# A change to a kernel

A Trainium2 kernel in raw Bass. Each change is traced through the code before it is run; then its result is given, and at the end why.

## The inputs

From the reference program:

~~~python
D_MODEL = 1024
BATCH = 1
SEQ = 1024
DEPTH = 1
HEAD_DIM = 64
POOL_WINDOWS = (2, 4, 8, 16)
POOL_GROUP = 64
POOL_WIDTH = POOL_GROUP * len(POOL_WINDOWS)
ATTN_CONFIGS = ((128, 1), (512, 4), (2048, 16))
HEADS_PER_GROUP = 4
N_ATTN_HEADS = HEADS_PER_GROUP * len(ATTN_CONFIGS)
ATTN_WIDTH = N_ATTN_HEADS * HEAD_DIM
MIX_WIDTH = POOL_WIDTH + ATTN_WIDTH
IN_PROJ_WIDTH = POOL_WIDTH + 3 * ATTN_WIDTH
ATTN_BLOCK = 64
PEER_HEADS = 8
PEER_N_KEYS = 128
PEER_N_EXPERTS = PEER_N_KEYS * PEER_N_KEYS
PEER_HALF = 128
PEER_QUERY_DIM = 2 * PEER_HALF
PEER_TOPK = 16
PEER_CHUNK = 128
RMS_EPS = 1e-6
NEG_INF = -1e30
kernel_name = "hybrid_pool_dilated_alibi_peer_block"
_drawn_inputs = setup_inputs
def setup_inputs(seed: int = 0) -> dict:
    key = jax.random.key(seed)
    ks = jax.random.split(key, 12)
    f32 = jnp.float32
    x = jax.random.normal(ks[0], (BATCH, SEQ, D_MODEL), f32)
    g_mix = 1.0 + 0.02 * jax.random.normal(ks[1], (DEPTH, D_MODEL), f32)
    w_in = jax.random.normal(ks[2], (DEPTH, D_MODEL, IN_PROJ_WIDTH), f32) * D_MODEL ** -0.5
    w_pool = jax.random.normal(ks[3], (DEPTH, len(POOL_WINDOWS), POOL_GROUP, POOL_GROUP), f32) * POOL_GROUP ** -0.5
    pool_scale = 1.0 + 0.02 * jax.random.normal(ks[4], (DEPTH, POOL_WIDTH), f32)
    w_out = jax.random.normal(ks[5], (DEPTH, MIX_WIDTH, D_MODEL), f32) * MIX_WIDTH ** -0.5
    g_ffn = 1.0 + 0.02 * jax.random.normal(ks[6], (DEPTH, D_MODEL), f32)
    w_peer_q = jax.random.normal(ks[7], (DEPTH, D_MODEL, PEER_HEADS * PEER_QUERY_DIM), f32) * D_MODEL ** -0.5
    peer_subkeys = jax.random.normal(ks[8], (DEPTH, PEER_HEADS, 2, PEER_N_KEYS, PEER_HALF), f32) * PEER_HALF ** -0.5
    peer_u = jax.random.normal(ks[9], (DEPTH, PEER_N_EXPERTS, D_MODEL), f32) * D_MODEL ** -0.5
    peer_v = jax.random.normal(ks[10], (DEPTH, PEER_N_EXPERTS, D_MODEL), f32) * PEER_HEADS ** -0.5
    g_final = 1.0 + 0.02 * jax.random.normal(ks[11], (D_MODEL,), f32)
    return {"x": x, "g_mix": g_mix, "w_in": w_in, "w_pool": w_pool, "pool_scale": pool_scale,
            "w_out": w_out, "g_ffn": g_ffn, "w_peer_q": w_peer_q, "peer_subkeys": peer_subkeys,
            "peer_u": peer_u, "peer_v": peer_v, "g_final": g_final}
def setup_inputs(seed=0):
    import zlib
    import numpy as np
    out = dict(_drawn_inputs(seed))
    spreads = {}
    factors = {'g_mix': 3.025, 'pool_scale': 9.841, 'g_final': 7.991, 'g_ffn': 8.0}
    for name, (base, spread) in spreads.items():
        noise = np.random.default_rng([zlib.crc32(name.encode()), seed]).standard_normal(out[name].shape)
        drawn = base * np.exp(spread * noise) if base else spread * noise
        out[name] = __import__('jax').numpy.asarray(drawn.astype(out[name].dtype))
    for name, factor in factors.items():
        out[name] = (out[name] * factor).astype(out[name].dtype)
    return out
~~~

## The kernel

This version passes the check below. Parts that the changes do not touch are left out, as marked.

~~~python
import concourse.bass as bass
from concourse import mybir
from contextlib import ExitStack
F32 = mybir.dt.float32
F32R = mybir.dt.float32r
U32 = mybir.dt.uint32
ALU = mybir.AluOpType
ACT = mybir.ActivationFunctionType
AX = mybir.AxisListType
P = 128
D = 1024
S = 1024
KC = D // P
NT = S // P
HALF = 512
DH = 64
GROUPS = 3
DIL = (1, 4, 16)
NRES = DIL
SPAN = 64
EPS = 1e-6
PH = 8
TOP = 16
NK = 128
FAR = 3.0e38
IN_PIECES = 2 + 6 * GROUPS
OUT_PIECES = KC
Q_PIECES = 2 * PH
# ... lines 29 to 31 left out
DT = NT - 1
DS = DT * P
MH = DS // 2
HT = (4, DT - 4)
TW = 32
STRIPS = DS // TW
BODIES = NK // 2
GR = 4
U_STEPS = P // GR
A_BODIES = 16
EXP_BODY = 14
A2_BODIES = U_STEPS - STRIPS
B0 = A_BODIES + A2_BODIES
C0 = B0 + STRIPS
V_STEPS1 = BODIES - C0
NG2 = NK // 8
assert U_STEPS - V_STEPS1 == NG2
VJ = 4
QT = S // 4
WO_EARLY = 3
UNITS = 16
def v_tiles(g):
    if g == 2:
        return [(r * SPAN, SPAN) for r in range(NRES[2])]
    length = S // NRES[g]
    out = []
    for r in range(NRES[g]):
        for x in range(length // P + 1):
            lo, hi = max(x * P - SPAN, 0), min(x * P + SPAN, length)
            out.append((r * length + lo, hi - lo))
    return out
def window(g, b):
    if g == 2:
        return b * P, 0, P, [(b, P)]
    per = S // NRES[g] // P
    r, x = b // per, b % per
    lo = SPAN if x == 0 else 0
    hi = 2 * P - SPAN if x == per - 1 else 2 * P
    return b * P - SPAN + lo, lo, hi - lo, [(r * (per + 1) + x, P - lo), (r * (per + 1) + x + 1, hi - P)]
def by_residue(ap, g, r0, nr, l0, nl):
    n = NRES[g]
    return ap.rearrange("p (l r) -> p r l", r=n)[:, r0:r0 + nr, l0:l0 + nl]
def build(nc, x, g_mix, w_in, w_pool, pool_scale, w_out, g_ffn, w_q, subkeys, u, u_rows, v, g_final,
          ident_c, iota_c, bias01_c, bias2_c, sel_c, edge_c, inv_c, out):
    ctx = ExitStack()
    with ctx:
        base = (nc.sbuf_base + 63) // 64 * 64
        def at(name, kb, shape, dt=F32):
            return nc.alloc_sbuf_tensor_at(name, shape, dt, offset=base + int(kb * 1024))
        def sem(name):
            return ctx.enter_context(nc.semaphore(name))
# ... lines 83 to 92 left out
        iota = at("iota", 124.5, [P, P])
# ... lines 94 to 111 left out
        PADW = S + 16
# ... lines 113 to 128 left out
        pos = at("pos", 202, [P, 2, PH, TOP], U32)
        posf = at("posf", 203, [P, 2, PH, TOP])
        top2 = at("top2", 204, [P, PH, TOP])
        gsum = at("gsum", 204.5, [P, 2, NT, PH])
        act_st = at("act_st", 64, [P, 2, DS])
        route = at("route", 72, [P, 3, NT, P])
        oneh = at("oneh", 84, [P, 2, 2, 4, P])
        strip_r = at("strip_r", 92, [P, 2, 3, TW])
        g_st = at("g_st", 138, [P, 2, NK, TW])
        route_t = at("route_t", 170, [P, 3, DS])
        rows = at("rows", 182, [P, GR, D])
        ya = at("ya", 198, [P, D])
        ids = at("ids", 205, [P, P], U32)
        uh = at("uh", 205.5, [P, P])
        ids4 = at("ids4", 206, [P, GR], U32)
        uh4 = at("uh4", 206.125, [P, GR])
        w4 = at("w4", 206.25, [P, GR])
        v_raw = [at(f"v_raw{s}", base, [P, VJ, D]) for s, base in enumerate((138, 0))]
        a_raw = [at(f"a_raw{s}", base, [P, VJ, HALF]) for s, base in enumerate((154, 16))]
        g_raw = [at(f"g_raw{s}", base, [P, HALF // TW, VJ * TW]) for s, base in enumerate((162, 24))]
        v_hi = at("v_hi", 32, [P, VJ, D], F32R)
        v_lo = at("v_lo", 48, [P, VJ, D], F32R)
        a_hi = at("a_hi", 96, [P, VJ, HALF], F32R)
        a_lo = at("a_lo", 104, [P, VJ, HALF], F32R)
        prod = at("prod", 112, [P, 2, HALF])
        zero = at("zero", 94, [P, HALF], F32R)
        y = at("y", 64, [P, DT, D])
        yo = at("yo", 182, [P, 4, D])
        bank = [ctx.enter_context(nc.psum_tensor(f"bank{k}", [P, HALF], F32)) for k in range(8)]
        act_d = nc.dram_tensor("act_d", [NK, P, DS], F32).ap()
        g_d = nc.dram_tensor("g_d", [STRIPS, P, NK, TW], F32).ap()
        x1_d = nc.dram_tensor("x1_d", [NT, P, D], F32).ap()
        cst_in = sem("cst_in")
        bias_in = sem("bias_in")
# ... lines 163 to 206 left out
        route_done = sem("route_done")
        m1_done = sem("m1_done")
        act_done = sem("act_done")
        act_out = [sem("act_out0"), sem("act_out1")]
        rt_done = sem("rt_done")
        rt_ev = sem("rt_ev")
        oh_cp = sem("oh_cp")
        oh_done = sem("oh_done")
        gp_done = sem("gp_done")
        gs_done = sem("gs_done")
        g_out = [sem("g_out0"), sem("g_out1")]
        ids_done = sem("ids_done")
        ids_cp = sem("ids_cp")
        row_in = [sem(f"row_in{r}") for r in range(GR)]
        row_used = sem("row_used")
        uh_cp = sem("uh_cp")
        uh_act = sem("uh_act")
        uh_gate = sem("uh_gate")
        w4_cp = sem("w4_cp")
        ya_in = sem("ya_in")
        v_in = [sem("v_in0"), sem("v_in1")]
        a_in = [sem("a_in0"), sem("a_in1")]
        g_in = [sem("g_in0"), sem("g_in1")]
        y_in = sem("y_in")
        z_set = sem("z_set")
# ... lines 232 to 243 left out
        v_rows = v.rearrange("j i d -> (j i) d")
        out_t = out.rearrange("a (t p) d -> (a t) p d", p=P)
        x_t = x.rearrange("a (t p) d -> (a t) p d", p=P)
        def bcast_row(row):
            return bass.AP(tensor=row.tensor, offset=row.offset, ap=[[0, P]] + [list(a) for a in row.ap[-1:]])
        PIECE_BANKS = [2, 4]
# ... lines 250 to 253 left out
        PJ_G = [PIECE_BANKS[2 + 6 * g + 5] for g in range(GROUPS)]
        PJ_IN = PIECE_BANKS[-1]
        for _ in range(Q_PIECES):
            PIECE_BANKS.append(PIECE_BANKS[-1] + 2)
        PJ_ALL = PIECE_BANKS[-1]
        def parts_by(g, k):
            n = 8 + len(v_tiles(g))
            m = n * (k + 2) // UNITS
            return 8 if m > 8 > n * (k + 1) // UNITS else min(m, n)
        FINAL = [*range(HT[0]), DT, *range(HT[0], DT)]
        AL_LESS, AL_ALL = 4, 12
        def score_bank(n):
            return 0 if n >= (GROUPS - 1) * UNITS and n % 2 else 4
        def stat_place(kind, g):
            return (2 + kind, g * QT) if g < GROUPS - 1 else (5, kind * QT)
        LO_BANKS = 2 * NT
        @block.sync
        def _(sp):
# ... lines 272 to 281 left out
            def load_piece(n, src):
                if n >= 2:
                    sp.wait_ge(lo_done, n - 1)
                sp.dma_start(w_raw[:, n % 2, :], src).then_inc(raw_in[n % 2], 16)
# ... lines 286 to 314 left out
            def first_half(it, last=False):
                for s in range(2):
                    if not last:
                        sp.wait_ge(lo_done, it * 2 + (W_U0 + s + 1))
                        sp.dma_start(w_raw[:, s, :], u_d[it * 2 + (2 + s)]).then_inc(raw_in[s], 16)
                    sp.wait_ge(act_done, it * 4 + (2 * s + 2))
                    sp.dma_start(act_d[it * 2 + s], act_st[:, s, :]).then_inc(act_out[s], 16)
# ... lines 322 to 324 left out
            sp.wait_ge(route_done, 1)
            sp.dma_start(ya[:, :], x1_d[DT]).then_inc(ya_in, 16)
            with sp.Fori(0, STRIPS // 2) as it:
                for s2 in range(2):
# ... lines 329 to 331 left out
            def load_v(it, s):
                sp.dma_start(v_raw[s][:, :, :], v[bass.ds(it * (2 * VJ) + VJ * s, VJ), :, :]
                             .rearrange("j p d -> p j d")).then_inc(v_in[s], 16)
            def load_a(hf, it, s):
                t0, n = hf * HALF, HT[hf] * P
                sp.dma_start(a_raw[s][:, :, 0:n],
                             act_d[bass.ds(it * (2 * VJ) + VJ * s, VJ), :, t0:t0 + n]
                             .rearrange("j p t -> p j t")).then_inc(a_in[s], 16)
            def load_g(hf, it, s):
                t0, n = hf * HALF, HT[hf] * P
                sp.dma_start(g_raw[s][:, 0:n // TW, :],
                             g_d[t0 // TW:(t0 + n) // TW, :, bass.ds(it * (2 * VJ) + VJ * s, VJ), :]
                             .rearrange("b p j t -> p b (j t)")).then_inc(g_in[s], 16)
            def loads(hf, it, s):
                load_v(it, s)
                load_a(hf, it, s)
                load_g(hf, it, s)
            for s in range(2):
                sp.wait_ge(g_out[s], 16 * STRIPS // 2)
                sp.wait_ge(act_out[s], 16 * VJ // 2)
            for k in range(3):
# ... lines 353 to 365 left out
            def free_raw(hf, it, s):
                sp.wait_ge(vl_done, it * (2 * VJ) + (hf * NK + VJ * s - VJ))
                sp.wait_ge(pd_done, it * (2 * VJ) + (hf * NK + VJ * s - VJ))
            for hf in range(2):
                for s in range(2):
                    if hf:
                        free_raw(hf, 0, s)
                    if hf or s:
                        loads(hf, 0, s)
                if hf == 0:
                    sp.dma_start(y[:, 0:DT, :], x1_d[0:DT].rearrange("t p d -> p t d")).then_inc(y_in, 16)
                with sp.Fori(1, NG2) as it:
                    for s in range(2):
                        free_raw(hf, it, s)
                        loads(hf, it, s)
            for n, i in enumerate(FINAL):
                sp.wait_ge(yo_done, n + 1)
                sp.dma_start(out_t[i], yo[:, n % 4, :]).then_inc(y_out[n % 4], 16)
            for k in range(4):
                sp.wait_ge(y_out[k], 16 * NT // 4)
        @block.gpsimd
        def _(pool):
            def lower(n, dst, hi):
                pool.wait_ge(hi_done, n + 1)
                nc.gpsimd.tensor_tensor(dst, w_raw[:, n % 2, :], hi, ALU.subtract).then_inc(lo_done, 1)
            for n in range(IN_PIECES):
                lower(n, w_lo[:, n % 2, :], w_hi[:, n % 2, :])
            for n in range(OUT_PIECES):
                lower(W_OUT0 + n, wo[n][:, 1, :], wo[n][:, 0, :])
            for n in range(Q_PIECES):
                lower(W_Q0 + n, w_lo[:, n % 2, :], w_hi[:, n % 2, :])
            def lower_u(it, s):
                pool.wait_ge(hi_done, it * 2 + (W_U0 + s + 1))
                nc.gpsimd.tensor_tensor(w_lo[:, s, :], w_raw[:, s, :], w_hi[:, s, :],
                                        ALU.subtract).then_inc(lo_done, 1)
            def next_ids(it, step0, first=False):
                if first:
                    pool.wait_ge(ids_done, 1)
                else:
                    pool.wait_ge(row_used, it * GR + GR * step0)
                nc.gpsimd.tensor_copy(ids4[:, :], ids[:, bass.ds(it * GR, GR)]).then_inc(ids_cp, 1)
                pool.wait_ge(ids_cp, it + (step0 + 1))
            def gather(table):
                for r in range(GR):
                    nc.gpsimd.indirect_dma_start(rows[:, r, :], None, table,
                                                 bass.IndirectOffsetOnAxis(ids4[:, r:r + 1], 0)).then_inc(row_in[r], 16)
            with pool.Fori(0, A_BODIES) as it:
                for s in range(2):
                    lower_u(it, s)
            next_ids(0, 0, first=True)
            lower_u(A_BODIES, 0)
            gather(u_rows)
            lower_u(A_BODIES, 1)
            with pool.Fori(1, U_STEPS) as it:
                next_ids(it, 0)
                lower_u(it + A_BODIES, 0)
                gather(u_rows)
                lower_u(it + A_BODIES, 1)
            with pool.Fori(0, V_STEPS1) as it:
                next_ids(it, U_STEPS)
                lower_u(it + C0, 0)
                gather(v_rows)
                lower_u(it + C0, 1)
            for hf in range(2):
                with pool.Fori(0, NG2) as it:
                    for s in range(2):
                        for j in range(VJ):
                            fetch = hf == 0 and s == 0 and j == 1
                            if fetch:
                                next_ids(it + V_STEPS1, U_STEPS)
                            pool.wait_ge(vh_done, it * (2 * VJ) + (hf * NK + VJ * s + j + 1))
                            nc.gpsimd.tensor_tensor(v_lo[:, j, :], v_raw[s][:, j, :], v_hi[:, j, :],
                                                    ALU.subtract).then_inc(vl_done, 1)
                            if fetch:
                                gather(v_rows)
        @block.scalar
        def _(act):
            def upper(n, dst):
                act.wait_ge(raw_in[n % 2], 16 * (n // 2 + 1))
                nc.scalar.activation(dst, w_raw[:, n % 2, :], ACT.Copy).then_inc(hi_done, 1)
            def upper_slot(n, m):
                if m >= 2:
                    act.wait_ge(pj_done, PIECE_BANKS[m - 2])
                upper(n, w_hi[:, n % 2, :])
            def norm_stats(k, i):
                norm_squares(k, i)
                norm_root(k, i)
            def norm_squares(k, i):
                if k * NT + i:
                    act.wait_ge(ss_done, k * NT + i)
                nc.scalar.activation(squares[:, :], xs[:, i, :], ACT.Square,
                                     accum_out=ss[:, k, i:i + 1]).then_inc(ss_done, 1)
            def norm_root(k, i):
                act.wait_ge(rs_done, 2 * (k * NT + i) + 1)
                nc.scalar.activation(std[:, k, i:i + 1], rstd[:, k, i:i + 1], ACT.Sqrt).then_inc(std_done, 1)
            def norm_upper(k, i):
                for c in range(2):
                    n = k * LO_BANKS + 2 * i + c
                    act.wait_ge(xt_done, n + 1)
                    nc.scalar.activation(h_hi[:, 4 * c:4 * c + 4, i * P:(i + 1) * P],
                                         bank[(4 if k else 0) + (2 * i + c) % 4][:, :]
                                         .rearrange("p (k t) -> p k t", k=4), ACT.Copy).then_inc(hh_done, 1)
# ... lines 468 to 481 left out
            def take(dst, src_of, scale=1.0):
                n = pj[0]
                act.wait_ge(pj_done, n + 1)
                nc.scalar.activation(dst, src_of(bank[n % 4]), ACT.Copy, scale=scale).then_inc(pj_free, 1)
                pj[0] = n + 1
# ... lines 487 to 539 left out
            for k in range(UNITS):
                exps(GROUPS - 1, k)
                if k in (2, 3, 5, 6):
                    n = (2, 3, 5, 6).index(k)
                    act.wait_ge(pool_ev, 4)
                    cols = slice(n % 2 * HALF, (n % 2 + 1) * HALF)
                    nc.scalar.activation(h_hi[:, n // 2, cols], pmix[:, n // 2, cols], ACT.Copy).then_inc(mx_hi, 1)
                if k in (4, 8, 12):
                    if k == 4:
# ... lines 549 to 557 left out
            for n in range(4 * GROUPS):
                act.wait_ge(bc_mul, n + 1)
                cols = slice(n % 2 * HALF, (n % 2 + 1) * HALF)
                nc.scalar.activation(h_hi[:, 2 + n // 2, cols], ot[:, n // 2, cols], ACT.Copy).then_inc(mx_hi, 1)
            act.wait_ge(bc_done, 4 * GROUPS)
            upper_slot(W_Q0, IN_PIECES)
# ... lines 564 to 570 left out
            def take_query(hp):
                if hp >= 2:
                    act.wait_ge(sc_done, 2 * (hp - 1))
                if hp == 0:
                    act.wait_ge(op_done, 2 * NT)
                for hf in range(2):
                    take(q2[:, hp % 2, hf * HALF:(hf + 1) * HALF], lambda b: b[:, :])
# ... lines 578 to 581 left out
            def chunk(it, s, first, ahead):
                if not first:
                    act.wait_ge(act_out[s], it * 16)
                for hf in range(2):
                    act.wait_ge(m1_done, it * 4 + (2 * s + hf + 1))
                    nc.scalar.activation(act_st[:, s, hf * MH:(hf + 1) * MH], bank[2 * s + hf][:, 0:MH],
                                         ACT.Gelu).then_inc(act_done, 1)
                if ahead:
                    act.wait_ge(raw_in[s], it * 16 + 16 * (W_U0 // 2 + 2))
                    nc.scalar.activation(w_hi[:, s, :], w_raw[:, s, :], ACT.Copy).then_inc(hi_done, 1)
# ... lines 592 to 601 left out
            def strip(it, s2, first):
                if not first:
                    act.wait_ge(g_out[s2], it * 16)
                for s in range(2):
                    for q in range(4):
                        n = 4 * s + q
                        act.wait_ge(gp_done, it * 16 + (8 * s2 + n + 1))
                        nc.scalar.activation(g_st[:, s2, :, 4 * n:4 * n + 4],
                                             bank[4 + n % 2][:, :].rearrange("p (t j) -> p j t", t=4),
                                             ACT.Copy).then_inc(gs_done, 1)
                    chunk(it * 2 + (B0 + s2), s, False, True)
            strip(0, 0, True)
            strip(0, 1, True)
            with act.Fori(1, STRIPS // 2) as it:
                for s2 in range(2):
                    strip(it, s2, False)
            act.wait_ge(uh_cp, U_STEPS)
            nc.scalar.activation(uh[:, :], uh[:, :], ACT.Gelu).then_inc(uh_act, 1)
            with act.Fori(C0, BODIES - 1) as it:
                for s in range(2):
                    chunk(it, s, False, True)
            for s in range(2):
                chunk(BODIES - 1, s, False, False)
            def upper_v(hf, it, s, j, first):
                n = hf * NK + VJ * s + j
                if j == 0:
                    act.wait_ge(v_in[s], it * 16 + (hf * 8 * (NK // VJ) + 16))
                if not first:
                    act.wait_ge(m2_done, it * (2 * VJ) + (n - VJ + 1))
                nc.scalar.activation(v_hi[:, j, :], v_raw[s][:, j, :], ACT.Copy).then_inc(vh_done, 1)
                act.wait_ge(pd_done, it * (2 * VJ) + (n + 1))
                n = HT[hf] * P
                nc.scalar.activation(a_hi[:, j, 0:n], prod[:, j % 2, 0:n], ACT.Copy).then_inc(ah_done, 1)
# ... lines 635 to 643 left out
            def final_squares(n):
                i = FINAL[n]
                if i < DT:
                    act.wait_ge(y_done, 2 * (i + 1))
                if n >= 4:
                    act.wait_ge(y_out[n % 4], 16 * (n // 4))
                nc.scalar.activation(yo[:, n % 4, :], y[:, i, :] if i < DT else ya[:, :], ACT.Square,
                                     accum_out=ss[:, 2, n:n + 1]).then_inc(ss_done, 1)
# ... lines 652 to 660 left out
        def _(dve):
            V = nc.vector
            def norm_scale(k, i, src, dst, done):
                n = k * NT + i
                dve.wait_ge(ss_done, n + 1)
                V.tensor_scalar(rstd[:, k, i:i + 1], ss[:, k, i:i + 1], 1.0 / D, EPS, ALU.mult,
                                ALU.add).then_inc(rs_done, 1)
                dve.wait_ge(std_done, n + 1)
                V.reciprocal(rstd[:, k, i:i + 1], std[:, k, i:i + 1]).then_inc(rs_done, 1)
                dve.wait_ge(rs_done, 2 * n + 2)
                if k < 2 and n >= 2:
                    dve.wait_ge(xt_done, 2 * (n - 1))
                V.scalar_tensor_tensor(out=dst, in0=src, scalar=rstd[:, k, i:i + 1], in1=gain[:, :],
                                       op0=ALU.mult, op1=ALU.mult).then_inc(done, 1)
            def norm_lower(k, i):
                for c in range(2):
                    n = k * LO_BANKS + 2 * i + c
                    dve.wait_ge(hh_done, n + 1)
                    cols = slice(i * P, (i + 1) * P)
                    V.tensor_tensor(h_lo[:, 4 * c:4 * c + 4, cols],
                                    bank[(4 if k else 0) + (2 * i + c) % 4][:, :].rearrange("p (k t) -> p k t", k=4),
                                    h_hi[:, 4 * c:4 * c + 4, cols], ALU.subtract).then_inc(hl_done, 1)
            dve.wait_ge(gain_in, 16)
            for i in range(NT):
# ... lines 685 to 690 left out
            st = [0]
            def step(ins, sem_=pool_st, count=st):
                ins.then_inc(sem_, 1)
                count[0] += 1
                dve.wait_ge(sem_, count[0])
# ... lines 696 to 714 left out
            for c in range(2):
                for hf in range(2):
                    n = 2 * c + hf
                    dve.wait_ge(pool_mm, n + 1)
                    V.tensor_scalar(pmix[:, c, hf * HALF:(hf + 1) * HALF], bank[6 + n % 2][:, :],
                                    pscale[:, c:c + 1], None, ALU.mult).then_inc(pool_ev, 1)
            def scores(g, k):
                n = g * UNITS + k
                c, b = k // NT, k % NT
                _, lo, w, _ = window(g, b)
                dve.wait_ge(qk_done, n + 1)
                if n >= 2:
                    dve.wait_ge(p_done, n - 1)
                for e in range(2):
                    table = bias2[:, 2 * c + e, :] if g == 2 else bias01[:, 4 * g + 2 * c + e, lo:lo + w]
                    V.tensor_tensor_reduce(sc[:, n % 2, e, lo:lo + w], bank[score_bank(n) + e][:, 0:w],
                                           table, 1.0, FAR, ALU.add, ALU.min,
                                           stat_nm[:, g, b, 2 * c + e:2 * c + e + 1]).then_inc(s_done, 1)
            def probs_out(g, k):
                n = g * UNITS + k
                dve.wait_ge(pt_done, n + 1)
                if n >= 2:
                    dve.wait_ge(pv_done, n - 1)
                tiles = window(g, k % NT)[3]
                for j, (_, rows) in enumerate(tiles):
                    src = bank[6][0:rows, :].rearrange("p (e j q) -> p e j q", e=2, j=2)[:, :, j, :]
                    dst = pt[0:rows, n % 2, :, :].rearrange("p (e j) q -> p e j q", e=2)[:, :, j, :]
                    ins = V.tensor_copy(dst, src)
                ins.then_inc(pt_ev, 1)
            def attn_out(g, k):
                n = g * UNITS + k
                c, b = k // NT, k % NT
                dve.wait_ge(pv_done, n + 1)
                per = S // NRES[g]
                if per >= P:
                    dst = by_residue(ot[:, 2 * g + c, :], g, b * P // per, 1, b * P % per, P)
                else:
                    dst = by_residue(ot[:, 2 * g + c, :], g, b * P // per, P // per, 0, per)
                V.tensor_copy(dst, bank[7][:, 0:P].rearrange("p (r l) -> p r l", l=min(per, P))).then_inc(ot_ev, 1)
            def quarter(kind, g):
                b, c0 = stat_place(kind, g)
                return bank[b][:, c0:c0 + QT].rearrange("p (r s) -> p s r", r=NRES[g])
            def natural(ap, g):
                return ap.rearrange("p (s r) -> p s r", r=NRES[g])
            dve.wait_ge(bias_in, 32)
            for n in range(GROUPS * UNITS + 2):
# ... lines 761 to 773 left out
                if 0 <= m - 8 < 4:
# ... lines 775 to 777 left out
                    V.tensor_tensor(h_lo[:, m // 2, cols], pmix[:, m // 2, cols], h_hi[:, m // 2, cols],
                                    ALU.subtract).then_inc(mx_lo, 1)
            al = [0]
            dve.wait_ge(st_ev, 4)
# ... lines 782 to 802 left out
            for n in range(4 * GROUPS):
                cols = slice(n % 2 * HALF, (n % 2 + 1) * HALF)
                dve.wait_ge(bc_done, n + 1)
                V.tensor_tensor(ot[:, n // 2, cols], ot[:, n // 2, cols], bank[n % 4][:, :],
                                ALU.mult).then_inc(bc_mul, 1)
            for n in range(4 * GROUPS):
                cols = slice(n % 2 * HALF, (n % 2 + 1) * HALF)
                dve.wait_ge(mx_hi, 4 + n + 1)
                V.tensor_tensor(h_lo[:, 2 + n // 2, cols], ot[:, n // 2, cols], h_hi[:, 2 + n // 2, cols],
                                ALU.subtract).then_inc(mx_lo, 1)
            dve.wait_ge(gain_in, 32)
            for i in range(NT):
                dve.wait_ge(x_in[i], 32)
                for hf in range(2):
                    n = 2 * i + hf
                    dve.wait_ge(op_done, n + 1)
                    cols = slice(hf * HALF, (hf + 1) * HALF)
                    V.tensor_tensor(xs[:, i, cols], bank[n % 4][:, :], xs[:, i, cols], ALU.add).then_inc(x1_done, 1)
                norm_scale(1, i, xs[:, i, :], xn[:, i % 2, :], xn_done)
                if i:
# ... lines 823 to 825 left out
            def group(instructions):
                for ins in instructions:
                    ins.then_inc(r_st, 1)
                    rs[0] += 1
                dve.wait_ge(r_st, rs[0])
# ... lines 831 to 848 left out
            for t in range(NT):
# ... lines 850 to 858 left out
                V.tensor_tensor(route[:, 2, t, :].rearrange("p (h k) -> p h k", h=PH), top2[:, :, :],
                                top2[:, :, 0:1].broadcast_to([P, PH, TOP]), ALU.subtract).then_inc(g_ask, 1)
                group([V.max_index(pos[:, 0, h, 0:8], top2[:, h, 0:8], cand[:, h, :]) for h in range(PH)]
                      + [V.max_index(pos[:, 0, h, 8:16], top2[:, h, 8:16], rep[:, h, :]) for h in range(PH)])
# ... lines 863 to 873 left out
            group([V.scalar_tensor_tensor(out=uh[:, :], in0=route[:, 1, DT, :], scalar=float(NK),
                                          in1=route[:, 0, DT, :], op0=ALU.mult, op1=ALU.add)])
            V.tensor_copy(ids[:, :], uh[:, :]).then_inc(ids_done, 1)
            dve.wait_ge(g_e, 1)
            gate = route[:, 2, :, :].rearrange("p t (h k) -> p t h k", h=PH)
            group([V.tensor_reduce(gsum[:, 0, :, :], gate, AX.X, ALU.add)])
            group([V.reciprocal(gsum[:, 1, :, :], gsum[:, 0, :, :])])
            V.tensor_tensor(gate, gate, gsum[:, 1, :, :].unsqueeze(3).broadcast_to([P, NT, PH, TOP]),
                            ALU.mult).then_inc(route_done, 1)
            def dots(it):
                for r in range(GR):
                    dve.wait_ge(row_in[r], it * 16 + 16)
                    V.tensor_tensor_reduce(rows[:, r, :], rows[:, r, :], xn[:, DT % 2, :], 1.0, 0.0, ALU.mult,
                                           ALU.add, uh4[:, r:r + 1]).then_inc(row_used, 1)
                dve.wait_ge(row_used, it * GR + GR)
                V.tensor_copy(uh[:, bass.ds(it * GR, GR)], uh4[:, :]).then_inc(uh_cp, 1)
                dve.wait_ge(uh_cp, it + 1)
            def add_rows(it):
                V.tensor_copy(w4[:, :], uh[:, bass.ds(it * GR, GR)]).then_inc(w4_cp, 1)
                dve.wait_ge(w4_cp, it + 1)
                for r in range(GR):
                    dve.wait_ge(row_in[r], it * 16 + 16 * (U_STEPS + 1))
                    V.scalar_tensor_tensor(out=ya[:, :], in0=rows[:, r, :], scalar=w4[:, r:r + 1], in1=ya[:, :],
                                           op0=ALU.mult, op1=ALU.add).then_inc(row_used, 1)
                    dve.wait_ge(row_used, it * GR + (GR * U_STEPS + r + 1))
            with dve.Fori(0, A2_BODIES) as it:
                dots(it)
            for n in range(6):
                w = HT[n % 2] * P
                dve.wait_ge(rt_done, n + 1)
                V.tensor_copy(route_t[:, n // 2, n % 2 * HALF:n % 2 * HALF + w], bank[4 + n % 4][:, 0:w]).then_inc(rt_ev, 1)
            dve.wait_ge(rt_ev, 6)
            def one_hots(it, s2, first):
                if not (isinstance(it, int) and it == 0):
                    dve.wait_ge(oh_done, it * 16 + (8 * s2 - 8))
                V.tensor_copy(strip_r[:, s2, :, :],
                              route_t[:, :, bass.ds(it * (2 * TW) + s2 * TW, TW)]).then_inc(oh_cp, 1)
                dve.wait_ge(oh_cp, it * 2 + (s2 + 1))
                for n in range(8):
                    if not (first and n < 2):
                        dve.wait_ge(gp_done, it * 16 + (8 * s2 + n - 1))
                    for k in range(4):
                        t = 4 * n + k
                        V.tensor_scalar(oneh[:, n % 2, 0, k, :], iota[:, :], strip_r[:, s2, 0, t:t + 1], None, ALU.is_equal)
                        ins = V.tensor_scalar(oneh[:, n % 2, 1, k, :], iota[:, :], strip_r[:, s2, 1, t:t + 1],
                                              strip_r[:, s2, 2, t:t + 1], ALU.is_equal, ALU.mult)
                    ins.then_inc(oh_done, 1)
                    if n == 3:
                        dots(it * 2 + (A2_BODIES + s2))
            one_hots(0, 0, True)
            one_hots(0, 1, False)
            with dve.Fori(1, STRIPS // 2) as it:
                for s2 in range(2):
                    one_hots(it, s2, False)
            V.memset(zero[:, :].bitcast(F32), 0.0).then_inc(z_set, 1)
            dve.wait_ge(uh_act, 1)
            V.tensor_tensor(uh[:, :], uh[:, :], route[:, 2, DT, :], ALU.mult).then_inc(uh_gate, 1)
            dve.wait_ge(uh_gate, 1)
            dve.wait_ge(ya_in, 16)
            with dve.Fori(0, V_STEPS1) as it:
                add_rows(it)
            dve.wait_ge(m1_done, 2 * NK)
            def gated(hf, it, s, j, first):
                n = hf * NK + VJ * s + j
                if j == 0:
                    dve.wait_ge(a_in[s], it * 16 + (hf * 8 * (NK // VJ) + 16))
                    dve.wait_ge(g_in[s], it * 16 + (hf * 8 * (NK // VJ) + 16))
                if not (first and j < 2):
                    dve.wait_ge(ah_done, it * (2 * VJ) + (n - 1))
                w = HT[hf] * P
                V.tensor_tensor(prod[:, j % 2, 0:w].rearrange("p (b t) -> p b t", t=TW),
                                a_raw[s][:, j, 0:w].rearrange("p (b t) -> p b t", t=TW),
                                g_raw[s][:, 0:w // TW, j * TW:(j + 1) * TW], ALU.mult).then_inc(pd_done, 1)
            def lower_a(hf, it, n, j):
                w = HT[hf] * P
                dve.wait_ge(ah_done, it * (2 * VJ) + (n + 1))
                V.tensor_tensor(a_lo[:, j, 0:w], prod[:, j % 2, 0:w], a_hi[:, j, 0:w],
                                ALU.subtract).then_inc(al_done, 1)
            def gated_group(hf, it, first):
                for s in range(2):
                    for j in range(VJ):
                        gated(hf, it, s, j, first and s == 0)
                        lower_a(hf, it, hf * NK + VJ * s + j, j)
                if hf == 0:
                    add_rows(it + V_STEPS1)
            def add_residual(i):
                dve.wait_ge(tile_done, i + 1)
                for c in range(2):
                    cols = slice(c * HALF, (c + 1) * HALF)
                    V.tensor_tensor(y[:, i, cols], y[:, i, cols], bank[2 * (i % 4) + c][:, :],
                                    ALU.add).then_inc(y_done, 1)
            gated_group(0, 0, True)
            with dve.Fori(1, NG2) as it:
                gated_group(0, it, False)
            dve.wait_ge(y_in, 16)
# ... lines 969 to 980 left out
        def _(pe):
            def both_halves(lhs_hi, lhs_lo, banks, done, n=HALF, between=None):
                for k in range(KC):
                    part = slice(k * P, (k + 1) * P)
                    for lhs, rhs in ((lhs_hi, h_hi), (lhs_hi, h_lo), (lhs_lo, h_hi)):
                        for h in range(2):
                            ins = pe.matmul(banks[h][:, 0:n], lhs[:, part], rhs[:, k, h * n:(h + 1) * n],
                                            start=(k == 0 and lhs is lhs_hi and rhs is h_hi),
                                            stop=(k == KC - 1 and lhs is lhs_lo))
                            if k == KC - 1 and lhs is lhs_lo:
                                ins.then_inc(done, 1)
                    if between is not None:
                        between(k)
            def norm_turn(k, i):
                n0 = k * NT + i
                pe.wait_ge(xn_done, n0 + 1)
                for c in range(2):
                    n = k * LO_BANKS + 2 * i + c
                    if 2 * i + c >= 4:
                        pe.wait_ge(hl_done, n - 3)
                    for q in range(4):
                        kc = 4 * c + q
                        ins = pe.transpose(bank[(4 if k else 0) + (2 * i + c) % 4][:, q * P:(q + 1) * P],
                                           xn[:, i % 2, kc * P:(kc + 1) * P], ident[:, :])
                    ins.then_inc(xt_done, 1)
# ... lines 1006 to 1010 left out
            def project(n):
                pe.wait_ge(lo_done, n + 1)
                b = pj[0]
                if b >= 4:
                    pe.wait_ge(pj_free, b - 2)
                both_halves(w_hi[:, n % 2, :], w_lo[:, n % 2, :], [bank[b % 4], bank[(b + 1) % 4]], pj_done)
                pj[0] = b + 2
            def project_half(n, h):
                pe.wait_ge(lo_done, n + 1)
                b = pj[0]
                pe.wait_ge(pj_free, b - 3)
                for k in range(KC):
                    part = slice(k * P, (k + 1) * P)
                    for lhs, rhs in ((w_hi, h_hi), (w_hi, h_lo), (w_lo, h_hi)):
                        ins = pe.matmul(bank[b % 4][:, :], lhs[:, n % 2, part], rhs[:, k, h * HALF:(h + 1) * HALF],
                                        start=(k == 0 and lhs is w_hi and rhs is h_hi),
                                        stop=(k == KC - 1 and lhs is w_lo))
                ins.then_inc(pj_done, 1)
                pj[0] = b + 1
# ... lines 1030 to 1048 left out
            def projection_parts(g, m0, m1):
                for m in range(m0, m1):
                    if m < 8:
                        project_half(2 + 6 * g + m // 2, m % 2)
                    else:
                        project_v(g, m - 8)
# ... lines 1055 to 1067 left out
            def turn(g, k):
                n = g * UNITS + k
                pe.wait_ge(p_done, n + 1)
                if n:
                    pe.wait_ge(pt_ev, n)
                _, lo, _, tiles = window(g, k % NT)
                for e in range(2):
                    for j, (_, rows) in enumerate(tiles):
                        c0 = lo if j == 0 else P
                        ins = pe.transpose(bank[6][0:rows, (2 * e + j) * P:(2 * e + j + 1) * P],
                                           pr[:, n % 2, e, c0:c0 + rows], ident[:, :])
                ins.then_inc(pt_done, 1)
# ... lines 1080 to 1108 left out
            def turn_stats(kind, g):
# ... lines 1110 to 1114 left out
                for b in range(NT):
                    t0 = b * P % per
                    for q in range(nq):
                        Q = t0 // steps + q
# ... lines 1119 to 1180 left out
            def key_scores(hp):
                pe.wait_ge(pj_free, PJ_IN + 2 * hp + 2)
                for q in range(2):
                    n = 2 * hp + q
                    if n >= 4:
                        pe.wait_ge(sc_free, n - 3)
                    for t in range(4):
                        ins = pe.matmul(bank[4 + n % 4][:, t * NK:(t + 1) * NK],
                                        q2[:, hp % 2, (4 * q + t) * P:(4 * q + t + 1) * P], sk[:, hp, :],
                                        start=True, stop=True)
                    ins.then_inc(sc_done, 1)
# ... lines 1192 to 1199 left out
            key_scores(Q_PIECES - 1)
            def chunk(it, s, first, between=None):
                pe.wait_ge(lo_done, it * 2 + (W_U0 + s + 1))
                if first:
                    pe.wait_ge(pj_free, PJ_ALL)
                else:
                    pe.wait_ge(act_done, it * 4 + (2 * s - 2))
                both_halves(w_hi[:, s, :], w_lo[:, s, :], [bank[2 * s], bank[2 * s + 1]], m1_done, MH, between)
# ... lines 1208 to 1213 left out
            for n in range(6):
                if n >= 4:
                    pe.wait_ge(rt_ev, n - 3)
                for q in range(HT[n % 2]):
                    ins = pe.transpose(bank[4 + n % 4][:, q * P:(q + 1) * P], route[:, n // 2, 4 * (n % 2) + q, :],
                                       ident[:, :])
                ins.then_inc(rt_done, 1)
            def gates(it, s2, n, first):
                pe.wait_ge(oh_done, it * 16 + (8 * s2 + n + 1))
                if not (first and n < 2):
                    pe.wait_ge(gs_done, it * 16 + (8 * s2 + n - 1))
                for k in range(4):
                    ins = pe.matmul(bank[4 + n % 2][:, k * NK:(k + 1) * NK], oneh[:, n % 2, 0, k, :],
                                    oneh[:, n % 2, 1, k, :], start=True, stop=True)
                ins.then_inc(gp_done, 1)
            def strip(it, s2, first):
                for s in range(2):
                    def between(k):
                        if k % 2 == 0:
                            gates(it, s2, 4 * s + k // 2, first)
                    chunk(it * 2 + (B0 + s2), s, False, between)
            pe.wait_ge(rt_ev, 6)
            strip(0, 0, True)
            strip(0, 1, False)
            with pe.Fori(1, STRIPS // 2) as it:
# ... lines 1239 to 1243 left out
            def products(hf, it, s, j):
                n = hf * NK + VJ * s + j
                pe.wait_ge(vl_done, it * (2 * VJ) + (n + 1))
                pe.wait_ge(al_done, it * (2 * VJ) + (n + 1))
                for q in range(HT[hf]):
                    toks = slice(q * P, (q + 1) * P)
                    for lhs, rhs in ((a_hi, v_hi), (a_hi, v_lo), (a_lo, v_hi)):
                        for c in range(2):
                            ins = pe.matmul(bank[2 * q + c][:, :], lhs[:, j, toks],
                                            rhs[:, j, c * HALF:(c + 1) * HALF], start=False, stop=True,
                                            skip_group_check=True)
                ins.then_inc(m2_done, 1)
# ... lines 1256 to 1271 left out
            pe.wait_ge(act_done, 2 * NK)
            pe.wait_ge(gs_done, 8 * STRIPS)
            for hf in range(2):
                for n in range(2 * HT[hf]):
# ... lines 1276 to 1286 left out
def kernel(x, g_mix, w_in, w_pool, pool_scale, w_out, g_ffn, w_peer_q, peer_subkeys, peer_u, peer_v, g_final):
# ... lines 1288 to 1290 left out
    def arr(a):
        return np.ascontiguousarray(a)
    w_in = np.asarray(w_in)[0]
    def cols(c0):
        return w_in[:, c0:c0 + P].reshape(KC, P, P).transpose(1, 0, 2).reshape(P, 1024)
    pool_w, attn_w = 256, 768
    pieces = [cols(0), cols(P)]
    for g in range(GROUPS):
        for part in range(2):
# ... lines 1300 to 1304 left out
    ins = {
        "x": arr(x),
        "g_mix": arr(g_mix),
        "w_in": np.stack(pieces),
        "w_pool": arr(np.asarray(w_pool)[0].reshape(2, 2 * DH, DH).transpose(1, 0, 2)),
        "pool_scale": arr(np.asarray(pool_scale)[0].reshape(2, P).T),
# ... lines 1311 to 1335 left out
        rows = slice(DH * (g % 2), DH * (g % 2) + DH)
# ... lines 1337 to 1343 left out
    aps = {n: nc.dram_tensor(f"in_{n}", a.shape, mybir.dt.from_np(a.dtype), kind="ExternalInput").ap()
           for n, a in ins.items()}
    out = nc.dram_tensor("out", (1, S, D), F32, kind="ExternalOutput").ap()
# ... lines 1347 to 1350 left out
~~~

## The check

Each version is built for the chip and then run in the instruction-level simulator with its race detector on. The run must end, and the outputs must be finite and agree with the reference within bounds. A version can fail by a data race, a semaphore race, a deadlock, NaN or inf, wrong values, a read of memory that it has not written, or a refusal by the build. The simulator fills memory that was never written with NaN and refuses most reads of bytes that still belong to an earlier tile.

## Change 1, to the kernel above

~~~diff
--- before.py
+++ after.py
@@ -40,12 +40,14 @@
 U_STEPS = P // GR
 A_BODIES = 16
 EXP_BODY = 14
-A2_BODIES = U_STEPS - STRIPS
+A2_BODIES = 4
 B0 = A_BODIES + A2_BODIES
 C0 = B0 + STRIPS
-V_STEPS1 = BODIES - C0
+UC_FIRST = A2_BODIES + STRIPS // 2
+UC_STEPS = U_STEPS - UC_FIRST
+assert UC_STEPS < BODIES - C0
 NG2 = NK // 8
-assert U_STEPS - V_STEPS1 == NG2
+assert U_STEPS == 2 * NG2
 VJ = 4
 QT = S // 4
 WO_EARLY = 3
@@ -132,17 +134,17 @@
         gsum = at("gsum", 204.5, [P, 2, NT, PH])
         act_st = at("act_st", 64, [P, 2, DS])
         route = at("route", 72, [P, 3, NT, P])
-        oneh = at("oneh", 84, [P, 2, 2, 4, P])
-        strip_r = at("strip_r", 92, [P, 2, 3, TW])
+        oneh = at("oneh", 84, [P, 2, 3, 4, P], F32R)
         g_st = at("g_st", 138, [P, 2, NK, TW])
-        route_t = at("route_t", 170, [P, 3, DS])
-        rows = at("rows", 182, [P, GR, D])
-        ya = at("ya", 198, [P, D])
+        route_t = at("route_t", 170, [P, 4, DS])
+        rows = at("rows", 184, [P, GR, D])
+        ya = at("ya", 200, [P, D])
         ids = at("ids", 205, [P, P], U32)
         uh = at("uh", 205.5, [P, P])
         ids4 = at("ids4", 206, [P, GR], U32)
         uh4 = at("uh4", 206.125, [P, GR])
-        w4 = at("w4", 206.25, [P, GR])
+        gate4 = at("gate4", 206.25, [P, GR])
+        strip_r = at("strip_r", 206.5, [P, 2, 4, TW])
         v_raw = [at(f"v_raw{s}", base, [P, VJ, D]) for s, base in enumerate((138, 0))]
         a_raw = [at(f"a_raw{s}", base, [P, VJ, HALF]) for s, base in enumerate((154, 16))]
         g_raw = [at(f"g_raw{s}", base, [P, HALF // TW, VJ * TW]) for s, base in enumerate((162, 24))]
@@ -153,7 +155,7 @@
         prod = at("prod", 112, [P, 2, HALF])
         zero = at("zero", 94, [P, HALF], F32R)
         y = at("y", 64, [P, DT, D])
-        yo = at("yo", 182, [P, 4, D])
+        yo = at("yo", 184, [P, 4, D])
         bank = [ctx.enter_context(nc.psum_tensor(f"bank{k}", [P, HALF], F32)) for k in range(8)]
         act_d = nc.dram_tensor("act_d", [NK, P, DS], F32).ap()
         g_d = nc.dram_tensor("g_d", [STRIPS, P, NK, TW], F32).ap()
@@ -210,6 +212,7 @@
         act_out = [sem("act_out0"), sem("act_out1")]
         rt_done = sem("rt_done")
         rt_ev = sem("rt_ev")
+        rt_hi = sem("rt_hi")
         oh_cp = sem("oh_cp")
         oh_done = sem("oh_done")
         gp_done = sem("gp_done")
@@ -222,7 +225,7 @@
         uh_cp = sem("uh_cp")
         uh_act = sem("uh_act")
         uh_gate = sem("uh_gate")
-        w4_cp = sem("w4_cp")
+        gate4_cp = sem("gate4_cp")
         ya_in = sem("ya_in")
         v_in = [sem("v_in0"), sem("v_in1")]
         a_in = [sem("a_in0"), sem("a_in1")]
@@ -416,23 +419,29 @@
             lower_u(A_BODIES, 0)
             gather(u_rows)
             lower_u(A_BODIES, 1)
-            with pool.Fori(1, U_STEPS) as it:
-                next_ids(it, 0)
-                lower_u(it + A_BODIES, 0)
+            def gathering_body(it, step):
+                next_ids(step, 0)
+                lower_u(it, 0)
                 gather(u_rows)
-                lower_u(it + A_BODIES, 1)
-            with pool.Fori(0, V_STEPS1) as it:
-                next_ids(it, U_STEPS)
-                lower_u(it + C0, 0)
-                gather(v_rows)
-                lower_u(it + C0, 1)
+                lower_u(it, 1)
+            with pool.Fori(1, A2_BODIES) as it:
+                gathering_body(it + A_BODIES, it)
+            with pool.Fori(0, STRIPS // 2) as it:
+                gathering_body(it * 2 + B0, it + A2_BODIES)
+                for s in range(2):
+                    lower_u(it * 2 + (B0 + 1), s)
+            with pool.Fori(0, UC_STEPS) as it:
+                gathering_body(it + C0, it + UC_FIRST)
+            with pool.Fori(C0 + UC_STEPS, BODIES) as it:
+                for s in range(2):
+                    lower_u(it, s)
             for hf in range(2):
                 with pool.Fori(0, NG2) as it:
                     for s in range(2):
                         for j in range(VJ):
-                            fetch = hf == 0 and s == 0 and j == 1
+                            fetch = s == 0 and j == 1
                             if fetch:
-                                next_ids(it + V_STEPS1, U_STEPS)
+                                next_ids(it + hf * NG2, U_STEPS)
                             pool.wait_ge(vh_done, it * (2 * VJ) + (hf * NK + VJ * s + j + 1))
                             nc.gpsimd.tensor_tensor(v_lo[:, j, :], v_raw[s][:, j, :], v_hi[:, j, :],
                                                     ALU.subtract).then_inc(vl_done, 1)
@@ -615,11 +624,11 @@
             with act.Fori(1, STRIPS // 2) as it:
                 for s2 in range(2):
                     strip(it, s2, False)
+            with act.Fori(C0, BODIES - 1) as it:
+                for s in range(2):
+                    chunk(it, s, False, True)
             act.wait_ge(uh_cp, U_STEPS)
             nc.scalar.activation(uh[:, :], uh[:, :], ACT.Gelu).then_inc(uh_act, 1)
-            with act.Fori(C0, BODIES - 1) as it:
-                for s in range(2):
-                    chunk(it, s, False, True)
             for s in range(2):
                 chunk(BODIES - 1, s, False, False)
             def upper_v(hf, it, s, j, first):
@@ -889,11 +898,11 @@
                 V.tensor_copy(uh[:, bass.ds(it * GR, GR)], uh4[:, :]).then_inc(uh_cp, 1)
                 dve.wait_ge(uh_cp, it + 1)
             def add_rows(it):
-                V.tensor_copy(w4[:, :], uh[:, bass.ds(it * GR, GR)]).then_inc(w4_cp, 1)
-                dve.wait_ge(w4_cp, it + 1)
+                V.tensor_copy(gate4[:, :], uh[:, bass.ds(it * GR, GR)]).then_inc(gate4_cp, 1)
+                dve.wait_ge(gate4_cp, it + 1)
                 for r in range(GR):
                     dve.wait_ge(row_in[r], it * 16 + 16 * (U_STEPS + 1))
-                    V.scalar_tensor_tensor(out=ya[:, :], in0=rows[:, r, :], scalar=w4[:, r:r + 1], in1=ya[:, :],
+                    V.scalar_tensor_tensor(out=ya[:, :], in0=rows[:, r, :], scalar=gate4[:, r:r + 1], in1=ya[:, :],
                                            op0=ALU.mult, op1=ALU.add).then_inc(row_used, 1)
                     dve.wait_ge(row_used, it * GR + (GR * U_STEPS + r + 1))
             with dve.Fori(0, A2_BODIES) as it:
@@ -901,7 +910,14 @@
             for n in range(6):
                 w = HT[n % 2] * P
                 dve.wait_ge(rt_done, n + 1)
-                V.tensor_copy(route_t[:, n // 2, n % 2 * HALF:n % 2 * HALF + w], bank[4 + n % 4][:, 0:w]).then_inc(rt_ev, 1)
+                cols = slice(n % 2 * HALF, n % 2 * HALF + w)
+                if n < 4:
+                    V.tensor_copy(route_t[:, n // 2, cols], bank[4 + n % 4][:, 0:w]).then_inc(rt_ev, 1)
+                else:
+                    V.tensor_copy(route_t[:, 2, cols].bitcast(F32R), bank[4 + n % 4][:, 0:w]).then_inc(rt_hi, 1)
+                    dve.wait_ge(rt_hi, n - 3)
+                    V.tensor_tensor(route_t[:, 3, cols], bank[4 + n % 4][:, 0:w], route_t[:, 2, cols],
+                                    ALU.subtract).then_inc(rt_ev, 1)
             dve.wait_ge(rt_ev, 6)
             def one_hots(it, s2, first):
                 if not (isinstance(it, int) and it == 0):
@@ -912,26 +928,30 @@
                 for n in range(8):
                     if not (first and n < 2):
                         dve.wait_ge(gp_done, it * 16 + (8 * s2 + n - 1))
-                    for k in range(4):
-                        t = 4 * n + k
-                        V.tensor_scalar(oneh[:, n % 2, 0, k, :], iota[:, :], strip_r[:, s2, 0, t:t + 1], None, ALU.is_equal)
-                        ins = V.tensor_scalar(oneh[:, n % 2, 1, k, :], iota[:, :], strip_r[:, s2, 1, t:t + 1],
-                                              strip_r[:, s2, 2, t:t + 1], ALU.is_equal, ALU.mult)
+                    shape = [P, 4, P]
+                    V.tensor_tensor(oneh[:, n % 2, 0, :, :], iota[:, :].unsqueeze(1).broadcast_to(shape),
+                                    strip_r[:, s2, 0, 4 * n:4 * n + 4].unsqueeze(2).broadcast_to(shape), ALU.is_equal)
+                    for t in range(4 * n, 4 * n + 4):
+                        for part in (1, 2):
+                            ins = V.tensor_scalar(oneh[:, n % 2, part, t % 4, :], iota[:, :],
+                                                  strip_r[:, s2, 1, t:t + 1], strip_r[:, s2, 1 + part, t:t + 1],
+                                                  ALU.is_equal, ALU.mult)
                     ins.then_inc(oh_done, 1)
-                    if n == 3:
-                        dots(it * 2 + (A2_BODIES + s2))
+                    if n == 3 and s2 == 0:
+                        dots(it + A2_BODIES)
             one_hots(0, 0, True)
             one_hots(0, 1, False)
             with dve.Fori(1, STRIPS // 2) as it:
                 for s2 in range(2):
                     one_hots(it, s2, False)
+            with dve.Fori(0, UC_STEPS) as it:
+                dots(it + UC_FIRST)
+            dve.wait_ge(gp_done, 8 * STRIPS)
             V.memset(zero[:, :].bitcast(F32), 0.0).then_inc(z_set, 1)
             dve.wait_ge(uh_act, 1)
             V.tensor_tensor(uh[:, :], uh[:, :], route[:, 2, DT, :], ALU.mult).then_inc(uh_gate, 1)
             dve.wait_ge(uh_gate, 1)
             dve.wait_ge(ya_in, 16)
-            with dve.Fori(0, V_STEPS1) as it:
-                add_rows(it)
             dve.wait_ge(m1_done, 2 * NK)
             def gated(hf, it, s, j, first):
                 n = hf * NK + VJ * s + j
@@ -954,8 +974,7 @@
                     for j in range(VJ):
                         gated(hf, it, s, j, first and s == 0)
                         lower_a(hf, it, hf * NK + VJ * s + j, j)
-                if hf == 0:
-                    add_rows(it + V_STEPS1)
+                add_rows(it + hf * NG2)
             def add_residual(i):
                 dve.wait_ge(tile_done, i + 1)
                 for c in range(2):
@@ -1223,8 +1242,9 @@
                 if not (first and n < 2):
                     pe.wait_ge(gs_done, it * 16 + (8 * s2 + n - 1))
                 for k in range(4):
-                    ins = pe.matmul(bank[4 + n % 2][:, k * NK:(k + 1) * NK], oneh[:, n % 2, 0, k, :],
-                                    oneh[:, n % 2, 1, k, :], start=True, stop=True)
+                    for part in (1, 2):
+                        ins = pe.matmul(bank[4 + n % 2][:, k * NK:(k + 1) * NK], oneh[:, n % 2, 0, k, :],
+                                        oneh[:, n % 2, part, k, :], start=(part == 1), stop=(part == 2))
                 ins.then_inc(gp_done, 1)
             def strip(it, s2, first):
                 for s in range(2):
~~~

### Trace

1. Hunks in order.
- Constants: `A2_BODIES = 4`, `UC_FIRST`, `UC_STEPS`; `V_STEPS1` goes.
- SBUF: `oneh` has three parts in F32R, `route_t` four rows, `rows` and `yo` move to 184, `ya` to 200, `strip_r` to 206.5, and `w4` becomes `gate4`.
- Semaphores: `rt_hi` is new; `w4_cp` becomes `gate4_cp`.
- Pool: u gathers are spread over other bodies; v gathers run in both halves of the second product.
- Act: the Gelu of `uh` moves to just before the last body.
- DVE: `route_t` gets hi and lo rows, the one-hots are rebuilt, `dots` are rescheduled, a `gp_done` wait precedes `memset(zero)`, and `add_rows` runs in both halves.
- PE: two matmuls per gate, banks 4 and 5.

2. Constants. DS = 896, so STRIPS = 28; U_STEPS = 32, NG2 = 16. The old A2_BODIES was also 4. B0 = 20, C0 = 48, UC_FIRST = 18, UC_STEPS = 14. Both asserts hold: 14 < 16 and 32 == 32.

3. SBUF in KiB.
- `oneh` is 2\*3\*4\*128\*4 = 12288 bytes, 84 to 96.
- `route_t` is 14336 bytes, 170 to 184. `rows` and `yo` are both 184 to 200. `ya` is 200 to 204.
- `strip_r` is 1024 bytes, 206.5 to 207.5, ending at 212480 bytes past `base`. The Trainium skill's SBUF page gives about 208 KiB usable, 212992 bytes, leaving 512 bytes less `base`, whose value is not printed. Tensors in the omitted allocation lines cannot be compared. Nothing printed refuses this.

4. Does `ya` at 200 to 204 overwrite live `pos` (202) or `posf` (203)? SP loads `ya` only after `sp.wait_ge(route_done, 1)`. DVE increments that after the printed `max_index` group, whose `group` waits on `r_st`, and after the routing derived from it. The overlap closes as far as printed.

5. Does `zero` (94 to 96) collide with the longer `oneh`? The second slot is 90 to 96. The new `dve.wait_ge(gp_done, 8 * STRIPS)` waits for 224, the last gate matmul. Closed.

6. Operands of the new gates. `iota` and `strip_r` broadcast over [128, 4, 128]; the scalars are [P, 1] fp32. `oneh` is written under its own F32R name in all three parts, 0 by the `tensor_tensor`, 1 and 2 by the loop. Row 2 of `route_t` is written through a bitcast, awaited with `rt_hi` n - 3 (1, then 2), and then subtracted; `rt_ev` still reaches 6. In PE, part 1 starts and part 2 stops on the same columns, back to back, so the next k's start does not interrupt an open sum. The values are 1 times hi plus 1 times lo. These are sound.

7. Does the `dots` and gather order match?
- Pool steps: 0; 1 to 3; `it + 4` for it 0 to 13, giving 4 to 17; then 18 to 31 in bodies 48 to 61. Bodies 62 and 63 only lower.
- DVE: 0 to 3 first; then `dots(it + A2_BODIES)` only at s2 == 0, giving 4 to 17; then 18 to 31.
- `row_in` is awaited at 16\*(step + 1), and the pool's wait of 4\*step on `row_used` precedes each overwrite. They match.

8. Can the moved Gelu hang? Act waits `uh_cp` = 32 after chunk 62. Step 31 is gathered in pool body 61, whose `lower_u` needs the `hi_done` that act gave in chunk 60. DVE does not need chunk 63 for it. No cycle.

9. V phase waits. `next_ids(it + hf * NG2, U_STEPS)` waits `row_used` at 4\*(it + 16hf + 32): 128 first, 252 for step 31. `add_rows` waits `row_in` at 16\*(step + 33). On `row_used`, each pool trip needs only the preceding DVE trip's `add_rows`. No cycle, and each gather follows the last read of the rows it replaces.

10. `add_rows` now runs to step 31, at the end of trip 15 of hf = 1. Who else writes 184 to 200? `yo`, by act: `nc.scalar.activation(yo[:, n % 4, :], y[:, i, :] ...)`. Before the change both buffers sat at 182, but `rows` was dead once hf = 0 ended. DVE's later `y_done` increments therefore put every row read before the first `yo` write.

11. What does `final_squares(0)` wait for now? FINAL[0] = 0 and i < DT, so `act.wait_ge(y_done, 2)`; n < 4 leaves out the `y_out` wait. `y_done` reaches 2 in `add_residual(0)`.

12. Could that residual come after the last `add_rows`? `add_residual(0)` reads banks 0 and 1. Half 0 fills `bank[2 * q + c]` for q 0 to 3, all eight banks, and half 1 sums into banks 0 to 5. Tile 0 must be read out before half 1 overwrites banks 0 and 1. If DVE entered half 1 first, those results would be gone unless PE waited for them. So `y_done` reaches 2 before half 1's products, far before `add_rows(31)`. The call sites are in omitted lines, but bank reuse fixes this order.

13. Last trip by hand. Act finishes `upper_v(1, 15, 1, 3)` with the `a_hi` copy and `ah_done`. DVE waits for that `ah_done`, does `lower_a`, copies `gate4`, then reads `rows[:, 0]` through `rows[:, 3]`. Act needs nothing from those instructions to start `final_squares(0)`: `y_done` has long passed 2. It writes `yo[:, 0]`, 184 to 188, the bytes of `rows[:, 0]`. If the squares start earlier, they overlap the gathers or row reads of half 1 as well. The last `row_used` increments are awaited by DVE itself; no printed act line waits on `row_used`.

14. Might a later chain order it? The n = 4 write waits `y_out[0]`, which depends through SP on `yo_done`, so the read of `ya` is plausibly ordered behind the final DVE work. That wait does not cover n = 0. The omitted lines around `final_squares` are not touched by the diff, and the printed function carries only the `y_done` wait for n = 0.

15. A further question: `uh` is now gated later by `route[:, 2, DT, :]`, at 83.5 to 84, inside `y` (64 to 92). SP's waits before loading `y` are partly in omitted lines 353 to 365, so this stays undecided.

16. Weighing: placement, counts and gate arithmetic hold on the printed lines. The extended life of `rows` against `yo` has no edge from the last row reads to act's first square. Act's write and DVE's reads fall at nearly the same time. The forecast is a data race on SBUF 184 to 200, which the detector should report before any wrong output is compared.

Verdict before the run: it fails with a data race (chance of passing: 8 in 100).

### Result

The version failed with a data race.

~~~text
RaceCondition: Single-core race (core 0)
WRITE(y_132) without proper synchronization with prior op READ(route_108) which is DVE instruction #3891, but this WRITE is only synchronized with DVE instructions through #3889. The current op is SDMA packets on HWDGE queue of SP (qSPDynamicHW) engines 0,1,2,3,4,5,6,7,8,9,10,11,12,13,14,15 (#372 on engine 0).
Prior Instruction I-5047 : DVE TensorTensor wait:S[uh_act]>=1 out=[dt.float32@uh_115_set:[[128, 128], [1, 128]]] in=[dt.float32@uh_115_set:[[128, 128], [1, 128]], dt.float32@route_108_set+2944:[[3072, 128], [1, 128]]] op=AluOpType.mult  update:S[uh_gate]++1
Current Instruction I-537 :  SP DMACopy out=[dt.float32@y_132_set:[[7168, 128], [1024, 7], [1, 1024]]] in=[dt.float32@x1_d_set:[[1024, 128], [131072, 7], [1, 1024]]] queue=qSPDynamicHW mode=Copy oob_is_err=True cce_op=AluOpType.bypass single_packet=False ant_dge_precooked=True  update:S[y_in]+=16
~~~

## Trying a fix

Step 15 found it: current I-537 is SP's `y` load (64 to 92); prior I-5047 (DVE #3891) reads `route` at 83.5, but the write's ordering reaches only #3889. `uh_gate` must order SP's load. Steps 10 to 14's `rows`/`yo` slip, if the left-out lines do not already close it, needs a final `row_used` wait.

~~~diff
--- before.py
+++ after.py
@@ -377,4 +377,5 @@
                         loads(hf, 0, s)
                 if hf == 0:
+                    sp.wait_ge(uh_gate, 1)
                     sp.dma_start(y[:, 0:DT, :], x1_d[0:DT].rearrange("t p d -> p t d")).then_inc(y_in, 16)
                 with sp.Fori(1, NG2) as it:
@@ -657,4 +658,6 @@
                 if n >= 4:
                     act.wait_ge(y_out[n % 4], 16 * (n // 4))
+                elif n == 0:
+                    act.wait_ge(row_used, 2 * GR * U_STEPS)
                 nc.scalar.activation(yo[:, n % 4, :], y[:, i, :] if i < DT else ya[:, :], ACT.Square,
                                      accum_out=ss[:, 2, n:n + 1]).then_inc(ss_done, 1)
~~~

`uh_gate` reaches 1 after the `route` read and needs nothing that SP issues after the `y` load. `row_used` ends at 128 + 128 = 256, so `yo` follows the last `rows` read. That second wait would hang only if act's left-out calls square before half 1 is done, which is unlikely. No storage changes; a fault in left-out lines remains the main risk. Chance of passing: 83 in 100.

The patched version passed the check.

The run confirms that the patched version passes the simulator's check; it was not run on a chip. `sp.wait_ge(uh_gate, 1)` cures the reported race and gives up the load's overlap with the gating. A wait in act before `chunk(BODIES - 1, ...)` would likely serve too. "needs a final `row_used` wait" rests on left-out lines: no run reported that race.

## Why change 1 failed

The rule is from the Trainium skill's architecture page: engines synchronize only through semaphores, and unsynced access to the same memory is a real hazard. Before the change the order was incidental: `add_rows(0)` followed the multiply, the pool's `V_STEPS1` loop waited on `row_used` before `lower_u(it + C0, ...)`, and later chunks and stores followed. A chip could gate `uh` with `x1_d` data if the load landed first; not run.

The trace in hindsight. The outcome was reached by another cause than the reported one: the finding was `rows` against `yo` at 184 KiB. The deciding place was step 15, which named the right bytes, "83.5 to 84, inside `y`", and left them "undecided"; the first result settles that doubt as the fault.

Step 16's "has no edge from the last row reads to act's first square" is stated as fact but rests on left-out lines. No run reported that race. The pass of the patched version does not decide it, since the patch adds an edge there.

Step 13 rests on the left-out call site of `final_squares` in the same way, at "Act needs nothing from those instructions to start `final_squares(0)`". Step 12 rests on bank reuse and is not at fault. The sizes and counts in steps 2, 3, 5, 7 and 9 recount correctly.

To carry over. When a change moves work or removes waits, take each write, a DMA's included, into bytes that another engine reads earlier, and find a semaphore chain from the last reader to the engine that issues the write.
